# A change to a kernel

A Trainium2 kernel in raw Bass. Each change is traced through the code before it is run; then its result is given, and at the end why.

## The inputs

From the reference program:

~~~python
D_MODEL = 2048
BATCH = 1
SEQ = 256
DEPTH = 2
N_HEADS_MLA = 8
QK_NOPE_DIM = 128
QK_ROPE_DIM = 64
V_HEAD_DIM = 128
Q_LORA_RANK = 512
KV_LORA_RANK = 256
D_MLA = N_HEADS_MLA * V_HEAD_DIM
ROPE_THETA = 10000.0
Q_BLOCK = 128
POOL_WINDOWS = (2, 4, 8, 16)
N_POOL_GROUPS = 4
POOL_GROUP_DIM = 128
D_POOL = N_POOL_GROUPS * POOL_GROUP_DIM
N_CONV_HEADS = 4
CONV_HEAD_DIM = 128
D_CONV = N_CONV_HEADS * CONV_HEAD_DIM
CONV_WIDTH = 3
D_MIX = D_MLA + D_POOL + D_CONV
SPLIT_SIZES = (Q_LORA_RANK, KV_LORA_RANK, QK_ROPE_DIM, D_MLA, D_POOL, D_POOL, D_CONV, D_CONV, D_CONV, D_CONV)
D_IN_PROJ = sum(SPLIT_SIZES)
LN_EPS = 1e-5
RMS_EPS = 1e-6
DEEPNORM_ALPHA = (2 * DEPTH) ** 0.25
DEEPNORM_BETA = (8 * DEPTH) ** -0.25
DEPTH_2 = 1
HEAD_DIM = D_MODEL // 16
FOX_HEADS = 6
SWA_HEADS = 6
SWA_KV_HEADS = 2
MEM_HEADS = 4
MEM_LEN = 256
WINDOW = 128
D_FF = 5632
EPS = 1e-6
NEG_INF = -1e30
FOX_W = FOX_HEADS * HEAD_DIM
SWA_Q_W = SWA_HEADS * HEAD_DIM
MEM_W = MEM_HEADS * HEAD_DIM
def setup_inputs(seed=0):
    out = dict(first_inputs(seed))
    for name, value in second_inputs(seed + 1).items():
        if name != "x":
            out[name + "_2"] = value
    return out
def setup_inputs(seed=0):
    import zlib
    import numpy as np
    out = dict(_drawn_inputs(seed))
    spreads = {}
    factors = {'emb_ln_g': 4.604,
     'emb_ln_b': 4.037,
     'q_norm_g': 8.0,
     'kv_norm_g': 8.0,
     'pool_scale': 3.94,
     'b_out': 18.048,
     'ln_g': 3.582,
     'ln_b': 2.944,
     'ffn1_norm_2': 6.46,
     'mix_norm_2': 6.278,
     'mem_norm_2': 8.0,
     'fox_q_gain_2': 8.0,
     'fox_k_gain_2': 8.0,
     'swa_q_gain_2': 8.0,
     'swa_k_gain_2': 8.0,
     'swa_sinks_2': 31.352,
     'mem_q_gain_2': 8.0,
     'mem_k_gain_2': 8.0,
     'ffn2_norm_2': 7.394}
    for name, (base, spread) in spreads.items():
        noise = np.random.default_rng([zlib.crc32(name.encode()), seed]).standard_normal(out[name].shape)
        drawn = base * np.exp(spread * noise) if base else spread * noise
        out[name] = __import__('jax').numpy.asarray(drawn.astype(out[name].dtype))
    for name, factor in factors.items():
        out[name] = (out[name] * factor).astype(out[name].dtype)
    return out
~~~

## The kernel

This version passes the check below. Parts that the changes do not touch are left out, as marked.

~~~python
from contextlib import ExitStack
import numpy as np
import concourse.bass as bass
from concourse import mybir
F32 = mybir.dt.float32
F32R = mybir.dt.float32r
I32 = mybir.dt.int32
ALU = mybir.AluOpType
ACT = mybir.ActivationFunctionType
AX = mybir.AxisListType
P = 128
D = 2048
S = 256
KT = D // P
TB = S // P
DEPTH = 2
HEADS = 8
ROPE = 64
QLAT, KVLAT = 512, 256
KQ, KKV = QLAT // P, KVLAT // P
LATS = KQ + KKV + 1
# ... lines 22 to 28 left out
CHUNKS = 2
CT = FT // CHUNKS
HALF = CT // 2
QUAD = 32
WIDE = 6
WIDE_TILES = 4
# ... lines 35 to 61 left out
class Region:
    def __init__(self, name, slabs, pieces, tiles, groups):
        self.name, self.n, self.pieces, self.tiles, self.groups = name, slabs, pieces, tiles, groups
        self.blocks = sum(pieces)
def plan():
# ... lines 67 to 73 stand in the diff
            Region(f"in_d{layer}", 13, (8, 8), 13, 2),
            Region(f"out{layer}", KT, (8, 8), 4 * TB, 2), Region(f"mem{layer}", 4, (8, 8), 2 * TB, 2)]
    for part in (1, 2):
        if part == 2:
            regions += [Region("nat0", 8, (8, 8), 2 * TB, 2), Region("heads", 20, (8, 8), 5 * TB, 2),
# ... lines 79 to 87 left out
    for r in regions:
        r.s0, r.t0, r.g0 = s, t, g
        r.spare = int(r.name[:3] == "mem")
# ... lines 91 to 109 stand in the diff
        r.looped = r.up
        if r.looped:
            assert r.t0 % 2 == 0
            r.loop = (4, 8, 4)
        r.span = 4 if r.up else WIDE
# ... lines 115 to 126 left out
REGIONS = plan()
REG = {r.name: r for r in REGIONS}
HEADS_T0 = REG["nat0"].t0 + TB
ORDER = [r.name for r in REGIONS]
# ... lines 131 to 144 left out
SPLIT = 2
def region_of(s):
    return next(r for r in REGIONS if r.s0 <= s < r.s0 + r.n)
def released(s, piece):
    r = region_of(s)
    at = r.g0 + (s - r.s0) * r.groups
# ... lines 151 to 167 left out
def head_steps(put, n, slot, last):
    put(slot, "scores", n)
    put(slot + 1, "exps", n)
    put(slot + 2, "turn", n)
# ... lines 172 to 177 stand in the diff
MIX_ORDER = [(2, 0, 1, 3)] * DEPTH + [(0, 1, 2, 3)]
# ... lines 179 to 185 stand in the diff
                steps.setdefault((r.name, slot - first), []).append(step)
    if layer == 0:
        put(9, "tables")
# ... lines 189 to 196 left out
    for n, cut in enumerate(zip(LAT_MOVES, LAT_MOVES[1:])):
        put(8 + n, "lat_move", layer, *cut)
    put(13, "lat_split", layer)
# ... lines 200 to 207 stand in the diff
        put(24 + 2 * g if g < 3 else 31, "pool", layer, g)
        put(25 + 2 * g, "silu", layer, 8 + g, 9 + g)
        put(33 + 4 * g, "silu", layer, 12 + g, 13 + g)
        put(34 + 4 * g, "conv", layer, g)
    for slot, c in zip((44, 45), MIX_ORDER[layer]):
# ... lines 213 to 226 left out
    def put(slot, *step):
        where = (("nat0", slot) if slot < 8 else ("heads", slot - 8) if slot < 28 else ("nat1", slot - 28)
                 if slot < 32 else ("mixout", slot - 32))
        steps.setdefault(where, []).append(step)
# ... lines 231 to 239 left out
    for n, slot in enumerate((10, 11, 12, 13, 14, 15, 18, 19, 20, 21, 22, 23, 26, 27, 30, 30)):
        head_steps(put, MLA_ALL + n, slot, slot + 3 if n < FOX0 + 2 else 32)
    for slot, c in ((25, 0), (29, 1), (31, 2), (32, 3)):
# ... lines 243 to 248 left out
def ffn_steps():
# ... lines 250 to 258 left out
    def put(r, slot, *step):
        if slot >= r.n:
            r, slot = REGIONS[REGIONS.index(r) + 1], slot - r.n
        steps.setdefault((r.name, slot), []).append(step)
    for r in REGIONS:
        for e in range(r.n // WIDE if r.wide else 0):
            w, end = r.wide0 + e, WIDE * (e + 1)
            last = end == r.n
            moves = (0, 6, 11, 16) if last and r.name[-1] == "0" else (0, 3, 6, 9, 12, 16) if last and r.name[4] == "2" else (0, 4, 8, 12, 16)
# ... lines 268 to 270 left out
            if r.name == "wide11":
                for n in range(WIDE_TILES):
                    put(r, end + (4 if last else 5) + n // 2, "gain", "mix", WIDE_TILES * e + n)
                put(r, end + 5, "wide_square", e)
                put(r, end + (5 if last else 6), "wide_fold", e)
# ... lines 276 to 282 stand in the diff
    rank = {"mixv": 0, "turn": 1, "silu": 2, "exps": 2, "shift": 2, "factor": 2, "forget": 2, "square": 3, "headnorm": 3, "scores": 5}
    return {k: sorted(v, key=lambda x: rank.get(x[0], 4)) for k, v in steps.items()}
STEPS = {}
for _l in range(DEPTH):
    STEPS.update(layer_steps(_l))
# ... lines 288 to 291 left out
def build(nc, t):
    with ExitStack() as ctx:
        cursor = [(nc.sbuf_base + 31) // 32 * 32]
        def at(name, shape, dt, offset=None):
            size = int(np.prod(shape[1:])) * 4
            if offset is None:
                offset = cursor[0]
                cursor[0] += (size + 31) // 32 * 32
            return nc.alloc_sbuf_tensor_at(name, shape, dt, offset=offset)
        raw = at("raw", [P, RAW, 16 * P], F32)
        high = at("high", [P, SPLIT, 16 * P], F32R)
        low = at("low", [P, SPLIT, 16 * P], F32R)
        xs = at("xs", [P, KT, 2 * S], F32R)
# ... lines 305 to 312 left out
        KB = 1024
# ... lines 314 to 324 left out
        lat = at("lat", [P, 8, S], F32, work)
# ... lines 326 to 334 left out
        mix = at("mix", [P, KT, S], F32, work + 46 * KB)
# ... lines 336 to 347 left out
        up = at("up", [P, S], F32)
        prod = at("prod", [P, S], F32)
        unit_at = cursor[0]
        unit_silu = at("unit_silu", [P, TB, S], F32, unit_at)
# ... lines 352 to 359 stand in the diff
        stage = at("stage", [P, TB, 2 * S], F32)
        scale_b = at("scale_b", [P, 2 * S], F32)
        mem_stat = at("mem_stat", [P, 50], F32)
# ... lines 363 to 365 left out
        unit = at("unit", [P, 1], F32)
# ... lines 367 to 389 left out
        def sem(name):
            return ctx.enter_context(nc.semaphore(name))
# ... lines 392 to 396 left out
        products = sem("products")
        low_ready = sem("low_ready")
        stored = sem("stored")
# ... lines 400 to 423 left out
        unit_scaled = sem("unit_scaled")
        wide_out, wide_turned, wide_added, wide_squared, wide_folded = (
            sem(n) for n in ("wide_out", "wide_turned", "wide_added", "wide_squared", "wide_folded"))
# ... lines 427 to 432 stand in the diff
        pool_ready = sem("pool_ready")
        negmax = sem("negmax")
        scores_done, shifted, exps, probs, turns, turned_s, mixed, head_out = (
# ... lines 436 to 455 left out
        def walk(eng, slot, between, chain=None):
            for name in ORDER:
                r = REG[name]
                between(name)
                if r.looped:
                    first, span, runs = r.loop
# ... lines 462 to 496 left out
        def following(r, k, i):
            if i is not None or k + 1 < r.n:
                return r, k + 1, i
            at_ = ORDER.index(r.name) + 1
# ... lines 501 to 549 left out
        def wait_added(eng, r, kt):
# ... lines 551 to 553 left out
            else:
                eng.wait_ge(stored, r.t0 + kt - tail + 1)
        def mix_split(name):
            return {"out0": 0, "out1": 1}.get(name)
        def natural_at(r, k):
            if r.name == "nat0":
                return ((0, 0), (0, 1), (0, 2), (1, 0), (1, 1), (1, 2), (0, 3), (1, 3))[k]
# ... lines 561 to 567 stand in the diff
            if r.kind == "down":
                return [(k // 2, 2, r.g0 + 2 * k + 2, 8)] if k % 2 else []
            at_ = r.g0 + r.groups * k
            if r.kind == "uq":
                return [(3 * k + m, 0, at_ + 1 + m, 0) for m in range(3)]
# ... lines 573 to 576 left out
            group, q_ = natural_at(r, k)
# ... lines 578 to 591 left out
            if r.name[:3] == "mem" and tile >= TB:
# ... lines 593 to 597 left out
        def natural_dest(r, tile):
            if r.name == "heads" or r.name == "nat0" and tile >= TB:
                return heads_in(tile % TB)[:, :]
            if r.name[:3] == "mem":
                return (memv, stage)[tile // TB][:, tile % TB, :]
            dest = {"nat0": v_nat, "nat1": v_nat}.get(r.name, v_mla)
            c = tile // TB if r.name != "nat1" else 1
# ... lines 605 to 611 stand in the diff
                return kn[:, tile, :]
            if r.name[:4] == "in_b":
                return branch[:, 3, :] if tile % 2 == 0 else mix[:, 8 + tile // 2, :]
            if r.name[:4] in ("in_c", "in_d"):
                g, e = divmod(tile + (1 if r.name[:4] == "in_c" else 3), 4)
                return mix[:, 12 + g, :] if e == 0 else branch[:, e - 1, :]
            raise AssertionError(r.name)
        def head_spec(n):
            if n < MLA_ALL:
                h = n % HEADS
                rope = (rope_first, rope_late)[h // 4][:, h % 4, :]
                qk = [(q[:, h, :], kn[:, h, :]), (rope, key_high[:, :]), (rope, key_low[:, h // 4, :])]
                return "mla", h, qk, [v_mla[:, b, h * P:(h + 1) * P] for b in range(TB)], h
            m = n - MLA_ALL
            if m < SWA0:
                return "mem", m, [(feat[:, m, :], memk[:, m, :])], [
                    memv[:, b, m * P:(m + 1) * P] for b in range(TB)], m
            if m < FOX0:
                h = m - SWA0
                kv = h // (SWA // SWA_KV)
                return "swa", h, [(feat[:, MEM + SWA_KV + h, :], feat[:, MEM + kv, :])], [
                    v_nat[:, b, kv * P:(kv + 1) * P] for b in range(TB)], 4 + (h - 2) % SWA
            h = m - FOX0
            k_at = MEM + SWA_KV + SWA + 4 * (h // 2) + h % 2
            return "fox", h, [(feat[:, k_at + 2, :], feat[:, k_at, :])], [
                v_nat[:, b, (SWA_KV + h) * P:(SWA_KV + h + 1) * P] for b in range(TB)], 10 + h
# ... lines 638 to 645 left out
        def flat(a):
            return a.rearrange("p b s -> p (b s)")
        def pool_bank(r, g):
# ... lines 649 to 655 stand in the diff
        def lat_bank(unit, b):
            return flat(score[b][:, :, :]) if unit else acc[b][:, :]
        def lat_gain(layer, n):
# ... lines 659 to 661 left out
        def acc_of(r, T):
            if four_banks(r):
                return (acc[0][:, :], acc[1][:, :], flat(score[0][:, :, :]), flat(score[1][:, :, :]))[T % 4]
            if r.name == "mixout" and T < r.t0 + 2 or last_in(r, T) or r.name == "nat0" and T >= r.t0 + 2:
                return flat(score[T % 2][:, :, :])
            return acc[T % 2][:, :]
# ... lines 668 to 680 stand in the diff
            cut = AT["upto"][0]
            for n in range(2 * TB):
                b, w = n // 2, slice(n % 2 * D // 2, (n % 2 + 1) * D // 2)
                eng.dma_start(x_tok[:, b, w], t["x"][:, b, w]).then_inc(x_in[n], 16)
            eng.dma_start(par[:, 0:cut], t["par"][:, 0:cut]).then_inc(par_in, 16)
            def slot(r, k, i):
# ... lines 687 to 690 left out
                if i is None and s < 2:
                    for m in range(2) if s == 0 else []:
                        for n in range(2):
                            w = slice(8 * P * n, 8 * P * (n + 1))
                            eng.dma_start(raw[:, m, w], t[r.array][m, :, w]).then_inc(first_in[2 * m + n], 16)
                else:
                    w = slice(0, sum(widths_of(r, k)))
                    eng.dma_start(raw[:, s % RAW, w], t[r.array][val(r.a0 + k, 4, i), :, w]).then_inc(loaded[s % RAW], 16)
                if r.name[:4] == "in_b" and k == 1:
                    eng.wait_ge(stored, REG[f"uk{r.layer}"].t0)
# ... lines 701 to 707 stand in the diff
                    eng.wait_ge(stored, r.t0 + TB)
                    eng.dma_start(mem_b[:, :, S:2 * S], t["mem"][:, 8 * r.layer:8 * r.layer + 8, :])\
                        .then_inc(mem_in[r.layer], 16)
                if r.kind == "lat" and k == 5:
                    if r.layer:
                        eng.wait_ge(products, r.g0)
# ... lines 714 to 727 left out
        def _(eng):
# ... lines 729 to 735 left out
            def product_natural(bank_, still, hi, lo, b, start, stop):
                xh, xl = still[:, b * P:(b + 1) * P], still[:, S + b * P:S + (b + 1) * P]
                eng.matmul(bank_, xh, hi, start=start, stop=False)
                eng.matmul(bank_, xl, hi, start=False, stop=False)
                return eng.matmul(bank_, xh, lo, start=False, stop=stop)
# ... lines 741 to 748 left out
            def slot(r, k, i):
# ... lines 750 to 758 left out
                pos_ = s % SPLIT
                def piece_ready(piece):
                    eng.wait_ge((lows_a, lows_b)[piece], val(s + 1, 4, i))
# ... lines 762 to 773 stand in the diff
                        eng.wait_ge(stored, REG[f"in_c{r.layer}"].t0 + 1)
                    elif r.name == "nat0":
                        eng.wait_ge(wide_out, 2 * (r.wide0 - (tile < 2)))
                    elif r.name == "heads" and tile < 2:
                        eng.wait_ge(stored, r.t0 + tile - 3)
                    elif last_in(r, r.t0 + tile):
                        eng.wait_ge(shifted, TB * HEADS * (r.layer + 1))
                    elif r.name[:3] == "out" and tile < 2:
                        eng.wait_ge(stored, r.t0 - 1)
                    elif r.kind == "down" and tile < 2:
# ... lines 784 to 786 left out
                    elif r.name == "mixout" and tile < 4:
                        eng.wait_ge(stored, r.t0)
                    elif r.t0 + tile >= 2:
                        eng.wait_ge(stored, val(r.t0 + tile - 1, per, i))
# ... lines 791 to 796 left out
                if r.name in TOGETHER and k == 0:
                    banks = bank_free(0, 4), bank_free(1, 4)
                    order = [(b, n) for cut in ((0, 8), (8, 12), (12, KT)) for n in range(2) for b in range(*cut)]
                    for b, n in order:
                        at_ = slice(b * P, (b + 1) * P)
# ... lines 802 to 804 left out
                        if b % 4 == 0 and n == 0:
                            eng.wait_ge(mix_l, 4 * DEPTH + b // 4 + 1)
# ... lines 807 to 810 left out
                        if n:
                            if b == KT - 1:
                                last.then_inc(products, 2)
                        elif b % 8 == 7:
# ... lines 815 to 820 stand in the diff
                        unit_bank_free(r, u, i)
                    if r.wide and u == 0:
                        eng.wait_ge(hidden_done, r.hidden0 + min(4 * q_ + 4, CT))
                    if r.up and r.name[-1] == "1" and k == 3:
# ... lines 825 to 827 left out
                    for piece in range(2):
                        piece_ready(piece)
                        for b in range(TB):
                            for c in range(per):
                                row = 4 * q_ + per * piece + c
                                if b == 0 and u == 0 and i is None and split_norm(r.name):
                                    wait_split(eng, split_norm(r.name), row)
                                at_ = column_of(r, piece) + 512 * c
# ... lines 836 to 913 left out
                else:
                    group, q_ = natural_at(r, k)
                    for piece in range(2):
# ... lines 917 to 921 left out
                        for b in range(TB):
                            tile = TB * group + b
                            a = bank_free(tile, 0) if q_ == 0 and piece == 0 else bank_of(r, tile)
                            for c in range(2 * piece, 2 * piece + 2):
                                w = slice(c * 512, (c + 1) * 512)
                                kt = 4 * q_ + c
                                at_ = kt
# ... lines 929 to 1126 left out
        def _(eng):
            def split_high(piece, r, k, i):
                s = r.s0 + k
                n, at_ = widths_of(r, k)[piece], piece * widths_of(r, k)[0]
# ... lines 1131 to 1135 left out
                to = column_of(r, piece)
                eng.activation(high[:, s % SPLIT, to:to + n], raw[:, s % RAW, at_:at_ + n], ACT.Copy).then_inc((highs_a, highs_b)[piece], 1)
            def slot(r, k, i):
# ... lines 1139 to 1153 left out
                done = tiles_done(r, k, i)
                early = early_of(r, done, nxt)
                for nth, (tile, per, prod_, pper) in enumerate(done + [(None,) * 4]):
                    if nxt and nth == early:
                        split_high(0, *nxt)
                        behind, at_ = unit_behind(r, k)
# ... lines 1160 to 1163 left out
                    T = r.t0 + tile
# ... lines 1165 to 1167 left out
                    if r.kind == "pool":
                        continue
                    if T == REGIONS[-1].t0 + TAIL_TILES - 1:
# ... lines 1171 to 1177 stand in the diff
                                   scale=0.5 if r.kind == "down" else 1.0).then_inc(low_ready, 1)
                if nxt and early < 0:
                    split_high(0, *nxt)
                if last_of_unit(r, k):
                    (unit_gates if r.up else wide_copies)(r, k + 1 - r.span, i)
            def unit_gates(r, k, i):
                eng.wait_ge(unit_scaled, int(r.name[2]))
                eng.wait_ge(stored, val(r.t0 + k, 4, i))
                for b in range(TB):
                    if b == 0:
                        eng.wait_ge(unit_half, halves_till(r, k, i))
                    else:
                        eng.wait_ge(products, val(r.g0 + 2 * k + 8, 8, i))
# ... lines 1191 to 1205 left out
            def natural_out(r, k, tile, prod_):
                if r.quiet:
                    return
                T, b = r.t0 + tile, tile % TB
# ... lines 1210 to 1234 left out
            def moments(name, c):
                eng.wait_ge(shifted_by, LAYER_NORMS.index(name))
                for b in range(TB):
                    chunk_there(eng, name, c, b)
                    src = token_major(name)[:, b, 512 * c:512 * (c + 1)]
                    for m, func in enumerate((ACT.Identity, ACT.Square)):
                        at_ = 8 * m + 4 * b + c
                        accumulate(accumulations(name, 2 + 4 * c + 2 * b + m), func, src, ln_sums[:, at_:at_ + 1],
                                   bias=ln_shift[:, b:b + 1])
            def layer_norm(name, fill):
# ... lines 1245 to 1268 left out
                for j in range(KT // 2):
# ... lines 1270 to 1279 left out
                    from_ = [turn_banks[j % 4][:, m * S:(m + 1) * S] for m in range(2)]
# ... lines 1281 to 1325 left out
            def do(kind, *a):
# ... lines 1327 to 1335 left out
                elif kind == "memory":
                    for n in range(*a):
                        src, to, gain, there = memory_tile(n)
# ... lines 1339 to 1383 left out
                elif kind == "lat_norm":
                    layer, unit = a
                    r = REG[f"lat{layer}"]
                    for b in range(TB):
                        if b == 0:
                            eng.wait_ge(lat_half, 2 * layer + unit + 1)
                        else:
                            eng.wait_ge(products, r.g0 + r.groups * (7 if unit else 4))
                        accumulate(accumulations(r.name, TB * unit + b), ACT.Square, lat_bank(unit, b)[:, 0:(QLAT, KVLAT)[unit]],
                                   lat_stat[:, 0, TB * unit + b:TB * unit + b + 1])
                    eng.wait_ge(lat_var, 2 * layer + unit + 1)
                    w = slice(TB * unit, TB * unit + TB)
                    eng.activation(lat_stat[:, 2, w], lat_stat[:, 1, w], ACT.Sqrt).then_inc(lat_root, 1)
                elif kind == "lat_copy":
                    layer, unit = a
                    eng.wait_ge(lat_scaled, 2 * layer + unit + 1)
                    if not unit:
                        eng.activation(lat_tok[:, 0, 0:QLAT], lat_bank(0, 0), ACT.Copy, scale=lat_stat[:, 3, 0:1]).then_inc(lat_out, 1)
                        return
                    half = ROPE // 2
                    for b in range(TB):
                        bank_ = lat_bank(1, b)
                        eng.activation(lat_tok[:, b, QLAT:QLAT + KVLAT], bank_[:, 0:KVLAT], ACT.Copy, scale=lat_stat[:, 3, TB + b:TB + b + 1])
                        quads = lat_tok[:, b, QLAT + KVLAT:].rearrange("p (n e f) -> p n e f", e=2, f=half)
                        first, second = (bank_[:, KVLAT + half * e:KVLAT + half * (e + 1)].unsqueeze(1).to_broadcast([P, 2, half])
                                         for e in range(2))
# ... lines 1410 to 1415 stand in the diff
                    eng.wait_ge(residual_done, layer + 1)
                    for n in range(KQ + KKV):
                        eng.activation(lats[:, n, 0:S], lat[:, n, :], ACT.Copy, scale=lat_gain(layer, n)).then_inc(lat_high, 1)
                elif kind == "rope_split":
                    layer = a[0]
                    eng.wait_ge(roped, 2 * layer + 2)
                    for half, to in enumerate((rope_first, rope_late)):
                        a_ = slice(ROPE * half, ROPE * half + ROPE)
                        eng.activation(to[a_, :, :], q[a_, HEADS:, :], ACT.Copy).then_inc(rope_high, 1)
                elif kind == "silu":
                    layer, lo, hi = a
                    eng.wait_ge(stored, gate_stored(layer, hi - 1))
                    eng.activation(mix[:, lo:hi, :], mix[:, lo:hi, :], ACT.Silu).then_inc(gated, 1)
                elif kind == "normed":
# ... lines 1430 to 1432 left out
                    for b in range(TB):
                        eng.wait_ge(stored, HEADS_T0 + TB * c + b + 1)
# ... lines 1435 to 1462 left out
                elif kind == "turn":
                    n = a[0]
# ... lines 1465 to 1470 stand in the diff
                    else:
                        eng.activation(out_[:, 0, :], turn_ps[:, 0, :], ACT.Copy)
                        eng.activation(out_[:, 1, P:S], turn_ps[:, 1, P:S], ACT.Copy).then_inc(turned_s, 1)
                elif kind == "mix_split":
                    layer, c = a
                    at_ = MIX_ORDER[layer].index(c)
# ... lines 1477 to 1479 left out
                    elif c == 2:
                        eng.wait_ge(stored, REG[f"in_d{layer}"].t0)
                        eng.wait_ge(scores_done, HEADS * (layer + 1))
                        eng.wait_ge(products, REG[f"in_d{layer}"].g0)
                    elif c == 3:
                        eng.wait_ge(mix_final, layer + 1)
                    else:
                        eng.wait_ge(head_out, HEADS * (layer + 1))
                    eng.activation(mixs[:, 4 * c:4 * c + 4, 0:S], mix[:, 4 * c:4 * c + 4, :], ACT.Copy).then_inc(mix_h, 1)
# ... lines 1489 to 1529 left out
        def _(eng):
            chain = Chain(eng, dve_order)
            step_ = chain.step
            def split_low(piece, r, k, i):
                s = r.s0 + k
                n, at_ = widths_of(r, k)[piece], piece * widths_of(r, k)[0]
# ... lines 1536 to 1539 left out
            def slot(r, k, i):
# ... lines 1541 to 1549 left out
                behind, at_ = unit_behind(r, k)
# ... lines 1551 to 1555 left out
                done = tiles_done(r, k, i)
# ... lines 1557 to 1573 left out
            def hidden_turn(r, k, i):
# ... lines 1575 to 1577 left out
                from_ = unit_prod[:, :, :].rearrange("p b (m j f) -> p j b m f", m=2, f=QUAD)
# ... lines 1579 to 1589 left out
            def store(r, k, i, tile, per):
# ... lines 1591 to 1612 left out
                    if r.name == "mem1" and tile >= TB:
# ... lines 1614 to 1640 left out
                elif r.kind == "pool":
                    eng.wait_ge(gated, gates_done(r.layer, 8 + tile))
                    ins = eng.scalar_tensor_tensor(out=mix[:, 8 + tile, :], in0=pool_bank(r, tile),
# ... lines 1644 to 1713 left out
            def do(kind, *a):
# ... lines 1715 to 1719 left out
                elif kind == "memory":
                    for n in range(*a):
                        src, to, gain, _ = memory_tile(n)
# ... lines 1723 to 1756 left out
                elif kind == "residual":
                    layer, c = a
                    w = slice(512 * c, 512 * (c + 1))
                    for b in range(TB):
                        ins = eng.scalar_tensor_tensor(out=x_tok[:, b, w], in0=z[:, b, w], scalar=ALPHA, in1=rows[:, 0, w],
                                                       op0=ALU.mult, op1=ALU.mult)
                    step_(ins)
                    for b in range(TB):
                        ins = eng.tensor_tensor(x_tok[:, b, w], x_tok[:, b, w], rows[:, 1, w], ALU.add)
# ... lines 1766 to 1780 left out
                elif kind == "wide_move":
                    w, first, end = a
                    eng.wait_ge(wide_out, 2 * w + 2)
                    from_ = wide_nat[:, :, :].rearrange("p b (m j f) -> p j b m f", m=WIDE_TILES, f=QUAD)
                    to = wide_turn[:, :, :].rearrange("p m (b q s) -> p q b m s", b=TB, s=QUAD)
# ... lines 1786 to 1795 left out
                elif kind == "wide_fold":
# ... lines 1797 to 1801 left out
                    ins = eng.tensor_tensor(late_moment[:, S:2 * S], late_moment[:, S:2 * S], sq[:, 0, :], ALU.add)
# ... lines 1803 to 1807 left out
                elif kind == "lat_norm":
                    layer, unit = a
                    w = slice(TB * unit, TB * unit + TB)
                    eng.wait_ge(accumulated, accumulations(f"lat{layer}", TB * unit + TB))
                    eng.tensor_scalar(lat_stat[:, 1, w], lat_stat[:, 0, w], 1.0 / (QLAT, KVLAT)[unit], RMS_EPS, ALU.mult, ALU.add)\
                        .then_inc(lat_var, 1)
                    eng.wait_ge(lat_root, 2 * layer + unit + 1)
                    eng.reciprocal(lat_stat[:, 3, w], lat_stat[:, 2, w]).then_inc(lat_scaled, 1)
                elif kind == "lat_copy":
                    layer, unit = a
                    if not unit:
                        eng.wait_ge(lat_scaled, 2 * layer + 1)
                        eng.tensor_scalar(lat_tok[:, 1, 0:QLAT], lat_bank(0, 1), lat_stat[:, 3, 1:2], None, ALU.mult)\
                            .then_inc(stored, LATS)
                elif kind == "lat_move":
                    layer, first, end = a
                    eng.wait_ge(lat_out, 2 * layer + 2)
                    eng.wait_ge(stored, REG[f"lat{layer}"].t0 + LATS)
                    from_ = lat_tok[:, :, :].rearrange("p b (m j f) -> p j b m f", m=8, f=QUAD)
                    to = lat[:, :, :].rearrange("p m (b q s) -> p q b m s", b=TB, s=QUAD)
                    for n, j in [divmod(at_, P // QUAD) for at_ in range(first, end)]:
# ... lines 1829 to 1834 stand in the diff
                        eng.wait_ge(lat_high, (KQ + KKV) * layer + n + 1)
                        ins = eng.scalar_tensor_tensor(out=lats[:, n, S:2 * S], in0=lat[:, n, :], scalar=lat_gain(layer, n),
                                                       in1=lats[:, n, 0:S].bitcast(F32), op0=ALU.mult, op1=ALU.subtract)
# ... lines 1838 to 1843 left out
                elif kind == "rope_k":
                    layer = a[0]
                    eng.wait_ge(tables, 1)
                    eng.wait_ge(lat_turned, layer + 1)
# ... lines 1848 to 1851 left out
                    for half in range(2):
                        a = slice(ROPE * half, ROPE * half + ROPE)
                        ins = eng.tensor_tensor(key_low[a, half, :], lat[a, 6, :], key_high[a, :].bitcast(F32), ALU.subtract)
                    ins.then_inc(roped, 1)
                    eng.wait_ge(roped, 2 * layer + 1)
                elif kind == "rope_q":
                    layer = a[0]
                    wide = [v[:, :].unsqueeze(1).to_broadcast([P, HEADS // 2, S]) for v in (cos, sin)]
# ... lines 1860 to 1942 left out
                elif kind == "mix_split":
# ... lines 1944 to 1946 left out
                    eng.tensor_tensor(mixs[:, w, S:2 * S], mix[:, w, :], mixs[:, w, 0:S].bitcast(F32), ALU.subtract)\
                        .then_inc(mix_l, 1)
                elif kind == "mixv":
                    n = a[0]
# ... lines 1951 to 1957 stand in the diff
                        eng.tensor_copy(mix[:, dest, :], head_ps[n % 2][:, 0:S]).then_inc(head_out, 1)
            def shifted_scores(n):
                what, h, _, _, _ = head_spec(n)
# ... lines 1961 to 1966 left out
                if what == "fox":
                    eng.wait_ge(decay_done, FOX // 2)
                    for b in range(TB):
                        w = keys_seen(what, b)
                        ins = eng.scalar_tensor_tensor(out=pr[:, b, 0:w], in0=sc[:, b, 0:w], scalar=cum[:, b, h:h + 1],
# ... lines 1972 to 1974 left out
                for b in range(TB):
                    w = keys_seen(what, b)
                    to, from_ = pr[:, b, 0:w], sc[:, b, 0:w]
                    if what == "mla":
                        ins = eng.scalar_tensor_tensor(out=to, in0=from_, scalar=MLA_SCALE, in1=causal[:, b, 0:w],
# ... lines 1980 to 1982 left out
                    elif what == "fox":
                        ins = eng.tensor_tensor(to, to, causal[:, b, 0:w], ALU.add)
                    else:
                        ins = eng.scalar_tensor_tensor(out=to, in0=dist[:, b, 0:w], scalar=-slope, in1=from_,
# ... lines 1987 to 2114 left out
        self.eng, self.sem, self.n, self.i, self.per = eng, sem, 0, None, 0
# ... lines 2116 to 2124 left out
def _tiles(w, columns=None):
# ... lines 2126 to 2128 left out
def _rows(w, per, width):
    k, n = w.shape
    a = w.reshape(k // P // per, per, P, n // width, width).transpose(3, 0, 2, 1, 4)
    return np.ascontiguousarray(a).reshape(-1, P, per * width)
# ... lines 2133 to 2136 left out
def layout(inp):
    a = {k: np.asarray(v) for k, v in inp.items()}
    arange = np.arange
    out = {}
# ... lines 2141 to 2151 stand in the diff
        keys = a["w_in"][l][:, QLAT:QLAT + KEYS].reshape(KT, P, KEYS)
        for k in range(4, 7):
            at_, n = lat_rows(k)
            lats[l, k, :, 0:2 * n * KEYS] = keys[at_:at_ + 2 * n].transpose(1, 0, 2).reshape(P, -1)
# ... lines 2156 to 2159 left out
    uq = [_tiles(a["w_uq"][l], np.concatenate([nope] + rope)) for l in range(DEPTH)]
    out["w_uq"] = np.concatenate([u.reshape(4, 3, P, QLAT).transpose(0, 2, 1, 3).reshape(4, P, 3 * QLAT) for u in uq])
    kcols = (arange(HEADS)[:, None] * 2 * P + arange(P)).ravel()
    out["w_uk"] = np.stack([_tiles(a["w_ukv"][l], kcols).transpose(1, 0, 2).reshape(P, -1) for l in range(DEPTH)])
# ... lines 2164 to 2169 left out
    for part in ("1", "2"):
# ... lines 2171 to 2178 left out
        down = a[f"ffn{part}_down_2"][0].reshape(CHUNKS, CT, P, KT // WIDE_TILES, 512)
        wide = np.zeros((CHUNKS, KT // WIDE_TILES, WIDE, P, 4, 512), np.float32)
# ... lines 2181 to 2183 left out
        wide = wide.reshape(CHUNKS, -1, P, D)
# ... lines 2185 to 2188 left out
        down = a[f"ffn{part}_down_2"][0].reshape(CHUNKS, 2, HALF, P, KT, P).transpose(0, 4, 1, 3, 2, 5)
# ... lines 2190 to 2193 left out
    nat = _rows(w[:, np.concatenate([sv, fv])], 4, 512)
# ... lines 2195 to 2198 left out
    heads = _rows(w[:, np.concatenate(order)], 4, 512)
# ... lines 2200 to 2243 left out
~~~

## The check

Each version is built for the chip and then run in the instruction-level simulator with its race detector on. The run must end, and the outputs must be finite and agree with the reference within bounds. A version can fail by a data race, a semaphore race, a deadlock, NaN or inf, wrong values, a read of memory that it has not written, or a refusal by the build. The simulator fills memory that was never written with NaN and refuses most reads of bytes that still belong to an earlier tile.

## Change 1, to the kernel above

~~~diff
--- before.py
+++ after.py
@@ -67,7 +67,8 @@
     regions = []
     for layer in range(DEPTH):
         regions += [
-            Region(f"lat{layer}", 7, (8, 8), LATS, 2), Region(f"in_a{layer}", 9, (8, 8), 9, 2), Region(f"uq{layer}", 4, (4, 8), 12, 3),
+            Region(f"lat{layer}", 7, (8, 8), LATS, 2), Region(f"gate{layer}", 8, (8, 8), 0, 2),
+            Region(f"in_a{layer}", 1, (8, 8), 1, 2), Region(f"uq{layer}", 4, (4, 8), 12, 3),
             Region(f"uk{layer}", 1, (8, 8), 8, 8), Region(f"uv{layer}", 2, (4, 4), 2 * TB, 2),
             Region(f"in_b{layer}", 8, (8, 8), 8, 2),
             Region(f"in_c{layer}", 2, (8, 8), 2, 2), Region(f"pool{layer}", 1, (2, 2), 4, 4),
@@ -91,19 +92,19 @@
         s, t, g = s + r.n, t + r.tiles + r.spare, g + r.n * r.groups
         r.l0 = lows
         r.up, r.wide = r.name[:2] == "up", r.name[:4] == "wide"
-        r.quiet = r.name[:3] == "out" or r.name == "mem1" or r.name[:4] == "pool" or r.up or r.name[:3] == "lat"
+        r.quiet = r.name[:3] == "out" or r.name == "mem1" or r.name[:4] == "pool" or r.up or r.name[:3] == "lat" or r.name[:4] == "gate"
         lows += 0 if r.quiet else r.tiles
         r.per = 2 if r.name[:3] == "mem" else 4
-        r.kind = next((k for n, k in (("up", "unit"), ("wide", "unit"), ("down", "down"), ("lat", "lat"), ("uq", "uq"), ("uk", "uk"), ("uv", "uv"),
+        r.kind = next((k for n, k in (("up", "unit"), ("wide", "unit"), ("down", "down"), ("lat", "lat"), ("gate", "gate"), ("uq", "uq"), ("uk", "uk"), ("uv", "uv"),
                                       ("pool", "pool"), ("mem", "natural"), ("nat", "natural"), ("heads", "natural"),
                                       ("out", "natural"))
                        if r.name.startswith(n)), "tile")
         r.layer = int(r.name[-1]) if r.name[-1].isdigit() else 0
-        r.array = {"in_": "w_in", "lat": "w_lat", "uq": "w_uq", "uk": "w_uk", "uv": "w_uv", "pool": "w_pool", "out": "w_out",
+        r.array = {"in_": "w_in", "lat": "w_lat", "gat": "w_gate", "uq": "w_uq", "uk": "w_uk", "uv": "w_uv", "pool": "w_pool", "out": "w_out",
                    "mem": "w_mem", "nat0": "w_first", "nat": "w_nat", "heads": "w_heads", "mixout": "w_mixout",
                    "up1": "w_up1", "up2": "w_up2", "wide1": "w_wide1", "wide2": "w_wide2", "down1": "w_down1",
                    "down2": "w_down2"}[
-                       next(n for n in ("in_", "lat", "uq", "uk", "uv", "pool", "out", "mem", "nat0", "nat", "heads",
+                       next(n for n in ("in_", "lat", "gat", "uq", "uk", "uv", "pool", "out", "mem", "nat0", "nat", "heads",
                                         "mixout", "up1", "up2", "wide1", "wide2", "down1", "down2") if r.name.startswith(n))]
         r.a0 = used.get(r.array, 0)
         used[r.array] = r.a0 + r.n
@@ -172,6 +173,7 @@
     put(last, "mixv", n)
 MLA_ALL = DEPTH * HEADS
 LAT_MOVES = (0, 3, 6, 10, 13, 16)
+GATE_MOVES = {13: 2, 14: 2, 15: 6, 16: 1, 17: 2, 18: 3}, {18: 1, 19: 3, 20: 2, 22: 1, 26: 1, 28: 4, 29: 1, 30: 3}
 SWA0, FOX0 = 4, 10
 PAIRS = ["mem_q", "mem_q", "swa_k", "swa_q", "swa_q", "swa_q", "fox_k", "fox_q", "fox_k", "fox_q", "fox_k", "fox_q"]
 SCORES_FIRST = [("scores", MLA_ALL + n) for n in (2, 3, 5, 6, 8, 9, 11)]
@@ -179,7 +181,7 @@
 def layer_steps(layer):
     steps = {}
     def put(slot, *step):
-        for name, first in (("lat", 0), ("in_a", LATS), ("uq", 16), ("uk", 20), ("uv", 21), ("in_b", 23), ("in_c", 31),
+        for name, first in (("lat", 0), ("gate", LATS), ("in_a", LATS + 8), ("uq", 16), ("uk", 20), ("uv", 21), ("in_b", 23), ("in_c", 31),
                             ("pool", 33), ("in_d", 34), ("out", 48)):
             r = REG[f"{name}{layer}"]
             if first <= slot < first + r.n:
@@ -200,8 +202,13 @@
     put(14, "rope_k", layer)
     put(23, "rope_q", layer)
     put(24, "rope_split", layer)
-    put(12, "silu", layer, 0, 4)
-    put(24, "silu", layer, 4, 8)
+    put(11, "gate_out", layer, 0)
+    put(15, "gate_out", layer, 1)
+    for unit, moves in enumerate(GATE_MOVES):
+        done = 0
+        for slot, n in moves.items():
+            put(slot, "gate_move", layer, unit, done, done + n)
+            done += n
     for h, slot in enumerate((25, 27, 29, 31, 35, 37, 39, 41)):
         head_steps(put, layer * HEADS + h, slot, slot + 4)
     for g in range(GROUPS):
@@ -276,7 +283,6 @@
     return steps
 TURNED_OVER = {("mixout", 2)}
 for _l in range(DEPTH):
-    TURNED_OVER |= {(f"in_a{_l}", 3)}
     TURNED_OVER |= {(f"in_b{_l}", k) for k in (1, 3, 5, 7)}
     TURNED_OVER |= {(f"in_d{_l}", k) for k in (0, 2, 4, 6, 8, 10)}
 def in_order(steps):
@@ -352,8 +358,10 @@
         unit_prod = at("unit_prod", [P, TB, S], F32, unit_at + 2 * KB)
         unit_turn = at("unit_turn", [P, 2, S], F32, unit_at + 4 * KB)
         wide_nat = at("wide_nat", [P, TB, 512], F32, unit_at + 6 * KB)
+        gate_first = at("gate_first", [P, TB, 4 * P], F32, cursor[0])
         prob = at("prob", [P, 2, TB, S], F32)
         lat_tok = at("lat_tok", [P, TB, 8 * P], F32, cursor[0])
+        gate_second = at("gate_second", [P, TB, 4 * P], F32, cursor[0] + 4 * KB)
         turned = at("turned", [P, TURNED, TB, S], F32)
         assert cursor[0] == memh_at + 16 * KB
         scale_a = at("scale_a", [P, 2 * S], F32)
@@ -427,6 +435,7 @@
         lat_half, lat_var, lat_root, lat_scaled, lat_out, lat_turned, lat_high, lat_ready = (
             sem(n) for n in ("lat_half", "lat_var", "lat_root", "lat_scaled", "lat_out", "lat_turned", "lat_high",
                              "lat_ready"))
+        gate_half, gate_out, gate_moved = sem("gate_half"), sem("gate_out"), sem("gate_moved")
         swapped = sem("swapped")
         roped, rope_high, rope_low = sem("roped"), sem("rope_high"), sem("rope_low")
         gated = sem("gated")
@@ -561,7 +570,7 @@
             return divmod(k, r.per)
         def tiles_done(r, k, i):
             T = r.t0
-            if r.kind in ("unit", "lat"):
+            if r.kind in ("unit", "lat", "gate"):
                 return []
             if r.kind == "tile":
                 return [(k, 4, r.g0 + 2 * k + 2, 8)]
@@ -605,7 +614,7 @@
             return dest[:, tile % TB, 512 * c:512 * (c + 1)]
         def tile_dest(r, tile):
             if r.name[:4] == "in_a":
-                return mix[:, 12 if tile == 8 else tile, :]
+                return mix[:, 12, :]
             if r.kind == "uq":
                 return q[:, tile, :]
             if r.kind == "uk":
@@ -649,7 +658,7 @@
             return (sums, acc[(r.t0 + 1) % 2])[g // 2][:, S * (g % 2):S * (g % 2) + S]
         def conv_tile(layer, n):
             if n == 0:
-                return REG[f"in_a{layer}"].t0 + 8
+                return REG[f"in_a{layer}"].t0
             return REG[f"in_c{layer}"].t0 + n - 1 if n < 3 else REG[f"in_d{layer}"].t0 + n - 3
         def last_in(r, T):
             return r.name[:4] == "in_d" and T == r.t0 + r.tiles - 1
@@ -668,13 +677,11 @@
         def lowsum_of(r, T):
             return (prod, up)[T % 2][:, :] if four_banks(r) and T % 4 >= 2 else lowsum[:, T % 2, :]
         def gate_stored(layer, tile):
-            if tile < 8:
-                return REG[f"in_a{layer}"].t0 + tile + 1
             if tile < 12:
                 return REG[f"in_b{layer}"].t0 + 2 * (tile - 8) + 2
             return conv_tile(layer, 4 * (tile - 12)) + 1
         def gates_done(layer, tile):
-            return 10 * layer + (tile // 4 + 1 if tile < 8 else tile - 5)
+            return 8 * layer + tile - 7
         block = ctx.enter_context(nc.Block())
         @block.sync
         def _(eng):
@@ -701,7 +708,7 @@
                     for a in range(0, P, ROPE // 2):
                         b = a ^ (ROPE // 2)
                         eng.dma_start(rope_b[a:a + ROPE // 2, :, :], q[b:b + ROPE // 2, HEADS:, :]).then_inc(swapped, 16)
-                if r.name == "in_a0" and k == 7:
+                if r.name == "gate0" and k == 7:
                     eng.wait_ge(residual_done, 1)
                     eng.dma_start(mem_tok[:, :, :], t["mem_tok"]).then_inc(mem_tok_in, 16)
                 if r.name[:3] == "out" and k == 8:
@@ -762,12 +769,11 @@
                 def bank_free(tile, per):
                     if r.name[:3] == "mem" and tile >= TB:
                         eng.wait_ge(turned_s, HEADS * (r.layer + 1))
-                    elif r.name[:4] == "in_a" and tile < 2:
-                        eng.wait_ge(lat_out, 2 * r.layer + 1)
-                        eng.wait_ge(stored, r.t0)
+                    elif r.name[:4] == "in_a":
+                        eng.wait_ge(gate_out, 4 * r.layer + TB)
                     elif four_banks(r):
-                        eng.wait_ge(stored, max(r.t0 + tile - 3, REG[f"in_a{r.layer}"].t0 + 8 + (r.t0 + tile) % 2))
-                        eng.wait_ge(lat_out, 2 * r.layer + 2)
+                        eng.wait_ge(stored, max(r.t0 + tile - 3, REG[f"in_a{r.layer}"].t0 + (r.t0 + tile) % 2))
+                        eng.wait_ge(gate_out, 4 * r.layer + (2 * TB if (r.t0 + tile) % 4 >= 2 else TB))
                     elif r.name[:4] == "in_b" and tile < 2:
                         eng.wait_ge(stored, r.t0 + tile - 3)
                     elif r.name[:4] == "in_d" and tile == 0:
@@ -815,6 +821,22 @@
                             last.then_inc(products, 1)
                 elif r.kind == "lat":
                     latents(r, k)
+                elif r.kind == "gate":
+                    unit, q_ = divmod(k, 4)
+                    if q_ == 0:
+                        eng.wait_ge(lat_out, 2 * r.layer + unit + 1)
+                        eng.wait_ge(stored, REG[f"in_a{r.layer}"].t0)
+                    for piece in range(2):
+                        piece_ready(piece)
+                        for b in range(TB):
+                            for c in range(2):
+                                row = 4 * q_ + 2 * piece + c
+                                w = slice(1024 * piece + 512 * c, 1024 * piece + 512 * c + 512)
+                                last = product_natural(lat_bank(unit, b), xs[:, row, :], high[:, pos_, w], low[:, pos_, w], b,
+                                                       row == 0, row == KT - 1)
+                            if b == 0 and row == KT - 1:
+                                last.then_inc(gate_half, 1)
+                        last.then_inc(products, 1)
                 elif r.kind == "unit":
                     u, q_ = divmod(k, r.span)
                     if q_ == 0:
@@ -1171,7 +1193,7 @@
                         continue
                     eng.wait_ge(products, val(prod_, pper, i))
                     if four_banks(r):
-                        eng.wait_ge(stored, max(T - 3, REG[f"in_a{r.layer}"].t0 + 8 + T % 2))
+                        eng.wait_ge(stored, max(T - 3, REG[f"in_a{r.layer}"].t0 + T % 2))
                     elif T >= 2:
                         eng.wait_ge(stored, val(T - 1, per, i))
                     eng.activation(lowsum_of(r, T), acc_of(r, T)[:, S:2 * S], ACT.Copy,
@@ -1410,6 +1432,17 @@
                         for n, e, from_ in ((0, 0, first), (0, 1, second), (2, 0, second), (2, 1, first)):
                             ins = eng.activation(quads[:, n:n + 2, e, :], from_, ACT.Copy)
                     ins.then_inc(lat_out, 1)
+                elif kind == "gate_out":
+                    layer, unit = a
+                    r = REG[f"gate{layer}"]
+                    if unit:
+                        eng.wait_ge(lat_turned, layer + 1)
+                    for b in range(TB):
+                        if b == 0:
+                            eng.wait_ge(gate_half, 2 * layer + unit + 1)
+                        else:
+                            eng.wait_ge(products, r.g0 + r.groups * 4 * (unit + 1))
+                        eng.activation((gate_first, gate_second)[unit][:, b, :], lat_bank(unit, b), ACT.Silu).then_inc(gate_out, 1)
                 elif kind == "lat_split":
                     layer = a[0]
                     eng.wait_ge(lat_turned, layer + 1)
@@ -1465,6 +1498,8 @@
                     eng.wait_ge(turns, n + 1)
                     if n >= TURNED:
                         eng.wait_ge(mixed, n - TURNED + 1)
+                    if head_spec(n)[0] == "mla" and n % HEADS in (2, 3):
+                        eng.wait_ge(gate_moved, 2 * (n // HEADS) + 2)
                     out_ = turned[:, n % TURNED, :, :]
                     if head_spec(n)[0] == "mem":
                         eng.activation(flat(out_), flat(turn_ps[:, :, :]), ACT.Copy).then_inc(turned_s, 1)
@@ -1829,6 +1864,15 @@
                         ins = eng.transpose(to[QUAD * j:QUAD * (j + 1), n, :, :, :], from_[QUAD * n:QUAD * (n + 1), j, :, :, :])
                     if end == (P // QUAD) ** 2:
                         ins.then_inc(lat_turned, 1)
+                elif kind == "gate_move":
+                    layer, unit, first, end = a
+                    eng.wait_ge(gate_out, 4 * layer + TB * (unit + 1))
+                    from_ = (gate_first, gate_second)[unit][:, :, :].rearrange("p b (m j f) -> p j b m f", m=4, f=QUAD)
+                    to = mix[:, 4 * unit:4 * unit + 4, :].rearrange("p m (b q s) -> p q b m s", b=TB, s=QUAD)
+                    for n, j in [divmod(at_, P // QUAD) for at_ in range(first, end)]:
+                        ins = eng.transpose(to[QUAD * j:QUAD * (j + 1), n, :, :, :], from_[QUAD * n:QUAD * (n + 1), j, :, :, :])
+                    if end == (P // QUAD) ** 2:
+                        ins.then_inc(gate_moved, 1)
                 elif kind == "lat_split":
                     layer = a[0]
                     for n in range(KQ + KKV):
@@ -1951,7 +1995,7 @@
                     what, h, _, _, dest = head_spec(n)
                     eng.wait_ge(mixed, n + 1)
                     if what == "mla":
-                        eng.wait_ge(gated, gates_done(n // HEADS, dest))
+                        eng.wait_ge(gate_moved, 2 * (n // HEADS) + dest // 4 + 1)
                         eng.tensor_tensor(mix[:, dest, :], head_ps[n % 2][:, 0:S], mix[:, dest, :], ALU.mult)\
                             .then_inc(head_out, 1)
                     else:
@@ -2141,11 +2185,11 @@
     starts = dict(zip(("q", "kv", "kr", "g", "p", "gp", "ch", "cb", "cc", "gc"),
                       np.cumsum([0, QLAT, KVLAT, ROPE, 1024, 512, 512, 512, 512, 512])))
     half = ROPE // 2
-    first = [starts["g"] + arange(1024)]
     pools, convs = ([starts[n] + g * P + arange(P) for g in range(GROUPS) for n in names]
                     for names in (("p", "gp"), ("gc", "ch", "cc", "cb")))
-    columns = np.concatenate(first + convs[:1] + pools + convs[1:])
+    columns = np.concatenate(convs[:1] + pools + convs[1:])
     out["w_in"] = np.concatenate([_tiles(a["w_in"][l], columns) for l in range(DEPTH)])
+    out["w_gate"] = np.concatenate([_rows(a["w_in"][l][:, starts["g"]:starts["g"] + 1024], 4, 512) for l in range(DEPTH)])
     lats = np.zeros((DEPTH, 7, P, D), np.float32)
     for l in range(DEPTH):
         lats[l, 0:4] = _rows(a["w_in"][l][:, 0:QLAT], 4, QLAT)
~~~

### Trace

1. The hunks in order.
- Plan: `in_a` (9 slabs, 9 tiles) becomes `gate` (8 slabs, 0 tiles, 2 groups) plus `in_a` (1 slab, 1 tile). `gate` is quiet, of kind "gate", and its array is `w_gate`.
- Steps: `GATE_MOVES` is added, `gate_out` goes to slots 11 and 15, and the silu steps on mix 0..7 go. `TURNED_OVER` loses `in_a` 3.
- SBUF: `gate_first` lies on `prob`, and `gate_second` on the upper half of `lat_tok`.
- Semaphores: `gate_half`, `gate_out` and `gate_moved` are added.
- `tiles_done`, `tile_dest`, `conv_tile`, `gate_stored` and `gates_done` are renumbered, and the `mem_tok` DMA moves to `gate0`, k 7.
- PE: the waits in `bank_free` change and a gate matmul branch is added.
- ACT: the four-bank wait changes, `gate_out` is added, and `turn` gains a wait.
- DVE: `gate_move` is added and `mixv` waits on it.
- Layout: gate columns leave `w_in` for `w_gate`.

2. Counts. LATS = 4+2+1 = 7. Slots: lat 0..6, gate 7..14, in_a 15, uq 16. The old `in_a` also covered 7..15, so `gate0` k 7 is slot 14, as before. Groups: 9*2 = 18 before, 16+2 = 18 now, so later `g0` values stand. Tiles fall by 8 per layer, which keeps T%2 and T%4. Layer 0: lat.t0 = 0, in_a.t0 = 7, uq.t0 = 8. Tiles in layer 0: 7+0+1+12+8+4+8+2+4+13+8+4, plus one spare, = 72. So lat1.t0 = 72, in_a1.t0 = 79 (odd again), uq1.t0 = 80.

3. Is the weight layout what PE reads? `_rows(w, 4, 512)` on [2048, 1024] reshapes to (4,4,128,2,512) and transposes to (2,4,128,4,512): slab 4*unit+q holds four rows of 512 columns. PE uses `row = 4*q_ + 2*piece + c` and `w = 1024*piece + 512*c`, which matches if the split writes piece 1 at column 1024. `column_of` is left out. `w_in` now has 1 + 8 + 15 = 24 tiles per layer, against slabs 1+8+2+13 = 24. Tile 0 is the first conv tile, which `tile_dest` sends to mix 12 and `conv_tile(layer,0)` names `in_a.t0`. The declaration of `t["w_gate"]` is not printed.

4. Gate accumulation. Unit 0 is k 0..3: row 0 gives start, row 15 stop. `lat_bank(0,b)` is acc[b], and `lat_bank(1,b)` is score[b], each 512 fp32, one bank. b=0 and b=1 are different banks, so interleaving them inside a piece clears nobody's bits. `gate_half` is raised once per unit on b=0's last matmul; the ACT wait is `2*layer+unit+1`: 1, 2, 3, 4. For b=1, `r.g0 + r.groups*4*(unit+1)` is g0+8 and g0+16; one increment per piece gives exactly 8 after k 3 and 16 after k 7. ACT reading acc[0] while PE finishes acc[1] is no collision. The Trainium skill's PSUM page says that MATMULs complete in program order, so the last one's increment covers the group.

5. Can gate matmuls overwrite latents still being read? Unit 0: acc[0] is read by ACT's `lat_copy` 0, which raises `lat_out` to 2L+1; acc[1] is read by DVE, which adds LATS to `stored`. PE waits for `lat_out` 2L+1 and `stored` in_a.t0 (7 = 0+7). Both readers are covered. Unit 1: both score banks are read by ACT before `lat_out` 2L+2, and PE waits exactly that at k 4. `lat_copy` 1's slot is unprinted, yet `lat_move` at slot 8 already waits on its increment, so slot 11 on PE raises no new cycle.

6. Banks after the gates. in_a tile T=7 uses acc[1]: it waits for `gate_out` 4L+2, after both unit 0 reads. uq T=8, acc[0]: stored >= max(5, 7) = 7, gate_out >= 2. T=9, acc[1]: stored >= max(6, 8) = 8, which is T=7 stored. T=10, score[0]: gate_out >= 4. T=11, score[1]: stored 8, gate_out 4. T=12, acc[0]: stored >= 9, after T=8. For the low sums, ACT at T=9 reuses lowsum[1] from T=7 and waits for stored 8; at T=7 it waits for 6, already met by the jump to 7. Layer 1: T=81 waits for 80, that is tile 79 stored. All agree.

7. SBUF aliases. `prob` is 2*2*256*4 = 4 KiB and `gate_first` 2*512*4 = 4 KiB at the same offset. `lat_tok` starts after it and takes 8 KiB; `gate_second` takes bytes 4..8 KiB, that is `lat_tok[:,1]` and turned slots 2 and 3 (2 KiB each).
Is `lat_tok` still being moved when `gate_second` is written? ACT waits for `lat_turned` L+1, raised by the last move (slot 12). That closes it.
Do heads overwrite `gate_first`? Unit 0 moves total 2+2+6+1+2+3 = 16, ending at slot 18. Head 0's first write of `prob` is DVE's `shifted_scores`, around slot 26, later on the same engine and behind DVE's own wait on `roped` in `rope_q` at slot 23, after the unit 0 moves; ACT's exps wait for DVE.
Does `turn` overwrite `gate_second`? Unit 1 moves total 1+3+2+1+1+4+1+3 = 16, ending at slot 30. Heads 0 and 1 use turned slots 0 and 1. Head 2 turns at slot 31 and waits for `gate_moved` 2L+2; head 10 in layer 1 has 10 % 4 = 2 and waits for 4. This assumes TURNED = 4, which is not printed. Heads 6 and 7 follow behind.
Layer 1's `gate_first` write waits for a PE increment issued after PE's layer 0 reads of `prob`.
Other overlays, `memh` and whatever `z` shares, sit in left-out lines; `prob` being written at slot 11 instead of about 26 depends on them.

8. Transposes. `from_` is [p, j=4, b=2, m=4, f=32], indexed to [32, b, m, f]; `to` is [p, q=4, b, m, s=32], indexed to [32, b, m, s]. Block (n, j) sends tokens 32n+s to partition 32j+f, so mix[4u+m] gets feature 128m+32j+f at token 128b+32n+s. It is the map that `mixv` needs for `dest` = h. The operands are fp32 in SBUF, in 32x32 blocks on VectorE, with the same form as `lat_move`.

9. Waits of the removed silu. `mixv` waits for `gate_moved` 2L + dest//4 + 1: head 0 needs 1 (DVE, slot 18), head 4 needs 2 (slot 30) with its `mixv` at slot 39. In layer 1 these are 3 and 4. The increment sits on the last transpose of a FIFO engine, and it is a semaphore wait between DVE producer and DVE reader, which the Trainium skill's VectorE page names as one of the cures for a same-engine read after a write. `gated` now gets 8 per layer: tile 8 gives 1, tile 11 gives 4, tile 12 gives 5, layer 1 tile 8 gives 9. The conv silus start at slot 33, after the pool silus at 25..31, so the order matches.

10. Could the new waits form a cycle? DVE slot 13 waits for ACT slot 11, which waits for PE slot 10. PE in_a (15) waits for ACT 11. PE uq (16) waits for ACT 15, which waits for PE 14 and DVE 12. DVE 18 waits for ACT 15. ACT 31 waits for DVE 30, whose `gate_out` wait has long been met. Every edge points to an earlier slot; splits run one or two slots ahead and need `high` and `low` buffers released by PE products, unaffected by these. The `TURNED_OVER` entry named a slab that no longer exists.

11. Weighing. No fault follows from the printed lines; bank, count and layout arithmetic close in both layers. The riskiest new access is `gate_second` over `lat_tok` and turned slots 2 and 3, closed by `eng.wait_ge(lat_turned, layer + 1)` before the write and by `eng.wait_ge(gate_moved, 2 * (n // HEADS) + 2)` before `turn` reuses it. What remains is unseen: `column_of`, `released`, the early overlays of `prob` and the declaration of `w_gate`. The forecast is a pass.

Verdict before the run: it passes the check (chance of passing: 83 in 100).

### Result

The version passed the check. It also gave the right result on a Trainium2 chip.

## Why change 1 passed

A near version failed with a data race:

~~~text
RaceCondition: Single-core race (core 0)
WRITE(turned_101) without proper synchronization with prior op READ(gate_second_100) which is DVE instruction #281, but this WRITE is only synchronized with DVE instructions through #280.
Prior Instruction I-17144 : DVE StreamTranspose wait:S[gate_out]>=4 out=[dt.float32@mix_79_set+132192:[[4096, 32], [128, 2], [256, 4], [1, 32]]] in=[dt.float32@gate_second_100_set+98336:[[1024, 32], [128, 8], [1, 32]]] 
Current Instruction I-12985 : ACT Activation wait:S[turns]>=3 out=[dt.float32@turned_101_set+1024:[[2048, 128], [1, 256]]] in=[dt.float32@turn_ps_set:[[512, 128], [1, 256]], 0, 1, 0] func=ActivationFunctionType.Copy 
~~~

From that version to this one:

~~~diff
--- before.py
+++ after.py
@@ -1499,4 +1499,6 @@
                     if n >= TURNED:
                         eng.wait_ge(mixed, n - TURNED + 1)
+                    if head_spec(n)[0] == "mla" and n % HEADS in (2, 3):
+                        eng.wait_ge(gate_moved, 2 * (n // HEADS) + 2)
                     out_ = turned[:, n % TURNED, :, :]
                     if head_spec(n)[0] == "mem":
~~~

The riskiest place is `gate_second`. It lies 4 KiB above the start of `turned`. The message gives `turned` a row of 2048 fp32, so TURNED is 4 with 2 KiB per slot, and `gate_second` covers slots 2 and 3.

DVE still reads it late. Unit 1 of `GATE_MOVES` does blocks 13, 14 and 15 at slot 30. ACT's `turn` of head 2, on another engine, comes at slot 31 and waits only for `turns` unless more is added.

The near version lacked the `gate_moved` wait in `turn`. Its message names that pair. The write is `turned_101_set+1024`, which is slot 2, under `turns >= 3`, so head 2. The read is `gate_second_100_set+98336` = 96*1024 + 32, partition 96 and j = 1, which is block 13, the first of slot 30. ACT was ordered with DVE only through #280.

`eng.wait_ge(gate_moved, 2 * (n // HEADS) + 2)` for heads 2 and 3 asks for the increment on the last unit 1 transpose. Heads 6 and 7 turn later on the same in-order engine.

The opposite hazard, overwriting latents in `lat_tok[:,1]`, is closed by `eng.wait_ge(lat_turned, layer + 1)` before unit 1 of `gate_out`.

The deciding rule comes from the message: a write by one engine must be synchronized with another engine's earlier read of the same bytes. Slot numbers order nothing between engines.

The trace in hindsight. The forecast was right. Step 7 decided it: it found `gate_second` on turned slots 2 and 3, put the last unit 1 moves at slot 30 and head 2's turn at slot 31, and closed the gap with the `gate_moved` wait. Step 11 named that same access as the riskiest.

Step 7 assumed TURNED = 4, and the near version's message confirms it. Steps 3 and 7 left open `column_of`, the declaration of `w_gate` and the early overlays of `prob`, and step 11 added `released`. The pass settles these for the checker, and the correct chip result shows right values there. The slot of the second `lat_copy`, unprinted in step 5, caused no deadlock.

To carry over. When a new buffer is laid over slots of a rotating buffer, find its last reader and the first writer of each covered slot. If they are on different engines, look for a wait that covers that last reader, such as one on its own increment, since a later step slot gives no order.
